# A change to a kernel

A Trainium2 kernel in raw Bass. Each change is traced through the code before it is run; then its result is given, and at the end why.

## The inputs

From the reference program:

~~~python
D_MODEL = 2048
BATCH = 1
SEQ = 1024
DEPTH = 1
D_MIX = D_MODEL
D_HGRN = D_MIX // 2
D_GLA = D_MIX - D_HGRN
HGRN_DK = 128
HGRN_HEADS = D_HGRN // HGRN_DK
HGRN_DV = D_HGRN // HGRN_HEADS
GLA_HEADS = 4
GLA_DK_TOTAL = D_GLA // 2
GLA_DK = GLA_DK_TOTAL // GLA_HEADS
GLA_DV = D_GLA // GLA_HEADS
GLA_GATE_RANK = 16
GLA_GATE_TAU = 16.0
PLE_DIM = 256
CHUNK = 64
EPS = 1e-6
IN_SPLITS = [D_HGRN, D_HGRN, D_HGRN, D_HGRN,
             GLA_DK_TOTAL, GLA_DK_TOTAL, D_GLA, D_GLA,
             GLA_GATE_RANK]
D_IN = sum(IN_SPLITS)
kernel_name = "hgrn2_gla_parallel_heads_ple"
_drawn_inputs = setup_inputs
def setup_inputs(seed: int = 0) -> dict:
    key = jax.random.key(seed)
    ks = jax.random.split(key, 16)
    f32 = jnp.float32
    nrm = lambda k, shape, s: (jax.random.normal(k, shape, f32) * s)
    gain = lambda k, shape: 1.0 + 0.02 * jax.random.normal(k, shape, f32)
    return {
        "x": jax.random.normal(ks[0], (BATCH, SEQ, D_MODEL), f32),
        "p": jax.random.normal(ks[1], (DEPTH, BATCH, SEQ, PLE_DIM), f32),
        "norm_mix_w": gain(ks[2], (DEPTH, D_MODEL)),
        "w_in": nrm(ks[3], (DEPTH, D_MODEL, D_IN), D_MODEL ** -0.5),
        "hgrn_lb": nrm(ks[4], (DEPTH + 1, D_HGRN), 0.1),
        "gla_gate_w2": nrm(ks[5], (DEPTH, GLA_GATE_RANK, GLA_DK_TOTAL), GLA_GATE_RANK ** -0.5),
        "gla_gate_b": nrm(ks[6], (DEPTH, GLA_DK_TOTAL), 0.01),
        "hgrn_norm_w": gain(ks[7], (DEPTH, D_HGRN)),
        "gla_norm_w": gain(ks[8], (DEPTH, D_GLA)),
        "w_out": nrm(ks[9], (DEPTH, D_MIX, D_MODEL), D_MIX ** -0.5),
        "ple_proj": nrm(ks[10], (DEPTH, PLE_DIM, D_MODEL), PLE_DIM ** -0.5),
        "ple_norm_w": gain(ks[11], (DEPTH, D_MODEL)),
        "ple_gate_norm_w": gain(ks[12], (DEPTH, D_MODEL)),
        "ple_gate_w": nrm(ks[13], (DEPTH, D_MODEL, D_MODEL), D_MODEL ** -0.5),
        "ple_gate_b": nrm(ks[14], (DEPTH, D_MODEL), 0.01),
        "final_norm_w": gain(ks[15], (D_MODEL,)),
    }
def setup_inputs(seed=0):
    import zlib
    import numpy as np
    out = dict(_drawn_inputs(seed))
    spreads = {}
    factors = {'norm_mix_w': 3.28,
     'hgrn_lb': 8.0,
     'gla_gate_b': 30.002,
     'hgrn_norm_w': 86.989,
     'gla_norm_w': 91.462,
     'ple_norm_w': 200.0,
     'ple_gate_norm_w': 64.0,
     'ple_gate_b': 200.0,
     'final_norm_w': 20.712}
    for name, (base, spread) in spreads.items():
        noise = np.random.default_rng([zlib.crc32(name.encode()), seed]).standard_normal(out[name].shape)
        drawn = base * np.exp(spread * noise) if base else spread * noise
        out[name] = __import__('jax').numpy.asarray(drawn.astype(out[name].dtype))
    for name, factor in factors.items():
        out[name] = (out[name] * factor).astype(out[name].dtype)
    return out
~~~

## The kernel

This version passes the check below. Parts that the changes do not touch are left out, as marked.

~~~python
from contextlib import ExitStack
import numpy as np
import concourse.bass as bass
from concourse import mybir
F32 = mybir.dt.float32
F32R = mybir.dt.float32r
U8 = mybir.dt.uint8
ALU = mybir.AluOpType
ACT = mybir.ActivationFunctionType
AX = mybir.AxisListType
P = 128
SEQ, D = 1024, 2048
KT = D // P
HALVES = 2
TH = SEQ // HALVES
C = 128
NC_ = TH // C
LEVELS = 7
NH, NG = 8, 4
HEADS = NH + NG
PLE = 256
RANK = 16
EPS = 1e-6
SCALE = float(P) ** -0.5
TAU = 16.0
LN_MIN = 1e-19
D_H = D // 2
SLABS_H, SLABS_G = 4, 6
I_SLABS = NH * SLABS_H + NG * SLABS_G
E_SLABS, E_TILES = 2, KT
O_SLAB = I_SLABS + E_SLABS
G_SLAB = O_SLAB + KT
SLABS = G_SLAB + KT
E_TILE = I_SLABS
O_TILE = E_TILE + E_TILES
G_TILE = O_TILE + KT
TILES = G_TILE + KT
assert SLABS % 2 == 0 and TILES % 2 == 0
SIGS = 3 * HEADS + KT
SIGMOIDS = 3 * NH + 2 * NG + KT
def slab_columns():
# ... lines 42 to 46 left out
    cols = []
    for n in range(NH):
        cols += [hi + n * P, hf + n * P, hq + n * P, hz + n * P]
    for m in range(NG):
        cols += [gv + 2 * m * P, gv + (2 * m + 1) * P, gk + m * P, gq + m * P,
                 gz + 2 * m * P, gz + (2 * m + 1) * P]
    return cols
class Steps:
    def __init__(self, eng, sem, spacer):
        self.eng, self.sem, self.n, self.spacer = eng, sem, 0, spacer
    def mark(self, ins):
        ins.then_inc(self.sem, 1)
        self.n += 1
    def wait(self):
        if self.n:
            self.eng.wait_ge(self.sem, self.n)
    def space(self):
        self.wait()
        self.mark(self.spacer())
    def fresh(self):
        self.space()
        if self.n:
            self.eng.wait_ge(self.sem, self.n)
            self.eng.sem_clear(self.sem)
            self.n = 0
def build(nc, x, x_feat, p, slabs, w_glr, w2, vec, lb_rows, masks, restart, ident_d, out, e_scratch):
    with ExitStack() as ctx:
        def sb(name, shape, dt=F32):
            return ctx.enter_context(nc.sbuf_tensor(name, shape, dt))
        def sem(name):
            return ctx.enter_context(nc.semaphore(name))
        act_hi = sb("act_hi", [P, KT, TH], F32R)
        act_lo = sb("act_lo", [P, KT, TH], F32R)
        feat = sb("feat", [P, KT, TH])
        w_hi = [sb(f"w_hi{i}", [P, 2, 1024], F32R) for i in range(2)]
        w_lo = [sb(f"w_lo{i}", [P, 2, 1024], F32R) for i in range(2)]
        w_raw = [sb(f"w_raw{j}", [P, 1024]) for j in range(2)]
        work = sb("work", [P, 22, TH])
        def unit(i, n=1):
            v = work[:, i:i + n, :]
            return v.rearrange("p n t -> p (n t)")
        v_feat = unit(0, 2)
        q_t, k_t, b_t = unit(2), unit(3), unit(4)
# ... lines 90 to 144 left out
        def bank(name):
            return ctx.enter_context(nc.psum_tensor(name, [P, 512], F32))
        acc = [bank("acc0"), bank("acc1")]
        lv_ps = [bank("lv0"), bank("lv1")]
        so_ps = [bank("so0"), bank("so1")]
# ... lines 150 to 156 left out
        raw_loaded = [sem("raw_loaded0"), sem("raw_loaded1")]
        w_hi_ready, w_lo_ready = sem("w_hi_ready"), sem("w_lo_ready")
        act_hi_ready, act_lo_ready = sem("act_hi_ready"), sem("act_lo_ready")
        xt_ready = sem("xt_ready")
        xss_ready, xvar_ready, xy0_ready, xn_ready = (sem(s) for s in ("xss_ready", "xvar_ready", "xy0_ready", "xn_ready"))
# ... lines 162 to 164 left out
        h1_ready, g_arg = sem("h1_ready"), sem("g_arg")
        acc_ready = sem("acc_ready")
        acc_free = [sem("acc_free0"), sem("acc_free1")]
        sp_ready, ls_ready, sig_ready = sem("sp_ready"), sem("ls_ready"), sem("sig_ready")
# ... lines 169 to 194 left out
        def tile_done(h, o):
            return h * TILES + (o + 3)
        def tile_free(h, half_no):
            return h * (TILES // 2) + (half_no + 2)
        block = ctx.enter_context(nc.Block())
        @block.sync
        def _(sp):
# ... lines 202 to 207 left out
            def load_constants():
                for dst, src in ((lb_sb[:, :, :], lb_rows), (w2_sb[0:2 * RANK, :], w2),
                                 (mask_f32, masks), (restart_sb[:, :], restart)):
                    sp.dma_start(dst, src).then_inc(const_loaded, 16)
                sp.dma_start(glr_raw, w_glr).then_inc(glrw_loaded, 16)
            def load_slab(h, s):
                g = h * SLABS + s
                for j in range(2):
                    sp.wait_ge(w_lo_ready, g * 2 + (j + 1))
                    sp.dma_start(w_raw[j][:, :], slabs[bass.ds(s, 1), j, :, :].rearrange("o p n -> (o p) n")
                                 ).then_inc(raw_loaded[j], 16)
            def store_out(h, n):
                sp.wait_ge(f_scaled, h * KT + (n + 1))
                sp.dma_start(out[h, n], feat[:, n, :]).then_inc(out_stored, 16)
            for h in range(HALVES):
                first_slabs = 5
                for s in range(first_slabs):
                    load_slab(h, s)
                    if h == 0 and s == 0:
                        load_constants()
                    if h and s >= 3:
                        for n in (range(8) if s == 3 else range(8, 16)):
                            store_out(h - 1, n)
# ... lines 231 to 236 left out
                def store_e(e):
                    sp.wait_ge(acc_free[e % 2], tile_free(h, (E_TILE + e) // 2))
                    sp.dma_start(e_scratch[e], e_buf[e % 2]).then_inc(e_stored[e % 2], 16)
# ... lines 240 to 245 left out
                def load_x_tile(i, par, wait):
                    if wait:
                        sp.wait_ge(acc_free[par], tile_free(h, i + (O_TILE // 2 - 1)))
                    sp.dma_start(xt_sb[par], x_feat[h, bass.ds(i * 2 + par, 1), :, :].rearrange("o p n -> (o p) n")
                                 ).then_inc(xb_loaded[par], 16)
                load_x_tile(0, 0, False)
                load_x_tile(0, 1, False)
                load_slab(h, O_SLAB + 2)
                with sp.Fori(0, (KT - 2) // 2) as i:
# ... lines 255 to 257 left out
                sp.wait_ge(h_added, h * KT + KT)
                def load_e(c, par, wait):
                    if wait:
                        sp.wait_ge(e_used, h * KT + (c - 1))
                    sp.dma_start(e_in[par], e_scratch[bass.ds(c, 1), :, :].rearrange("o p n -> (o p) n")
                                 ).then_inc(e_loaded[par], 16)
                load_e(0, 0, False)
                load_e(1, 1, False)
                load_slab(h, G_SLAB + 1)
                for c in range(2, 6):
                    load_slab(h, G_SLAB + c)
                    load_e(c, c % 2, True)
                    if h < HALVES - 1:
                        sp.dma_start(x_in[:, c - 2, :], x[h + 1, c - 2]).then_inc(x_loaded[c - 2], 16)
                with sp.Fori(2, (KT - 2) // 2) as i:
                    for par in range(2):
                        load_slab(h, i * 2 + (G_SLAB + 2 + par))
                        load_e(i * 2 + (2 + par), par, True)
            for n in range(16):
                store_out(HALVES - 1, n)
            sp.wait_ge(out_stored, HALVES * KT * 16)
        @block.gpsimd
        def _(pool):
            for s, credit in ((w_lo_ready, 2), (acc_ready, 2), (acc_free[0], 1), (acc_free[1], 1),
                              (ls_ready, 1), (o_copied, 1), (y_ready, 1), (masked, 2)):
                pool.sem_inc(s, credit)
            with pool.Fori(0, HALVES * SLABS // 2) as i:
                for par in range(2):
                    for j in range(2):
                        pool.wait_ge(w_hi_ready, i * 4 + (2 * par + j + 1))
                        nc.gpsimd.tensor_tensor(w_lo[par][:, j, :], w_raw[j][:, :],
                                                w_hi[par][:, j, :].bitcast(F32), ALU.subtract
                                                ).then_inc(w_lo_ready, 1)
        @block.tensor
        def _(pe):
            def passes(ps, lhs_hi, lhs_lo, rhs_hi, rhs_lo, start, stop):
                nc.tensor.matmul(ps, lhs_lo, rhs_hi, start=start, stop=False)
                nc.tensor.matmul(ps, lhs_hi, rhs_lo, start=False, stop=False)
                return nc.tensor.matmul(ps, lhs_hi, rhs_hi, start=False, stop=stop)
            def slab(h, s, par, half_no, hooks=None, act_from=None, last_use=False,
                     ends_first=False):
                hooks = hooks or {}
                pe.wait_ge(acc_free[par], h * (TILES // 2) + (half_no + 1))
                g = h * SLABS + s
                order = [KT - 2, KT - 1] + list(range(KT - 2)) if ends_first else list(range(KT))
                for step, k in enumerate(order):
                    if step % 8 == 0:
                        half = 1 if ends_first else step // 8
                        pe.wait_ge(w_hi_ready, g * 2 + (half + 1))
                        pe.wait_ge(w_lo_ready, g * 2 + (half + 3))
                    if act_from is not None:
                        pe.wait_ge(act_hi_ready, h * (3 * KT) + (act_from + k + 1))
                        pe.wait_ge(act_lo_ready, h * (3 * KT) + (act_from + k + 1))
                    cols = slice((k % 8) * P, (k % 8 + 1) * P)
                    last = passes(acc[par][:, :], w_hi[par][:, k // 8, cols], w_lo[par][:, k // 8, cols],
                                  act_hi[:, k, :], act_lo[:, k, :], step == 0, step == KT - 1)
                    if step == KT - 1:
                        last.then_inc(acc_ready, 1)
                    elif last_use and k % 4 == 3:
                        last.then_inc(act_free, 1)
                    if step in hooks:
                        hooks[step]()
            def v_transpose(R, nb, h, half_no):
                pe.wait_ge(glrt_ready, h + 1)
                pe.wait_ge(acc_free[nb - 1], tile_free(h, half_no))
                pe.wait_ge(y_ready, R + 1)
                for vb in range(nb):
                    for c in range(NC_):
                        last = nc.tensor.transpose((tr_ps, ms_ps)[vb][:, c * P:(c + 1) * P],
                                                   v_feat[:, vb * TH + c * C:vb * TH + (c + 1) * C], ident[:, :])
                last.then_inc(vtr_ready, 1)
            def k_transpose(R):
                pe.wait_ge(kt_ready, R + 1)
                pe.wait_ge(v_ready, R + 1)
                for c in range(NC_):
                    last = nc.tensor.transpose(tr_ps[:, c * P:(c + 1) * P], kt[:, c * C:(c + 1) * C], ident[:, :])
                last.then_inc(kttr_ready, 1)
                pe.wait_ge(qk_ready, R + 1)
                for c in range(NC_):
                    last = nc.tensor.matmul(ms_ps[:, c:c + 1], qk[:, c * C:(c + 1) * C], ones[:, 0:1],
                                            start=True, stop=True)
                last.then_inc(dgps_ready, 1)
            def so_view(nb, c):
                return so_ps[(c * nb) // NC_][:, (c * nb) % NC_ * P:((c * nb) % NC_ + nb) * P]
            def state_update(R, nb):
                pe.wait_ge(ktpos_ready, R + 1)
                pe.wait_ge(o_copied, R + 1)
                for c in range(NC_):
                    last = nc.tensor.matmul(so_view(nb, c), kt_pos[:, c * P:(c + 1) * P],
                                            v_pos[:, c * nb * P:(c + 1) * nb * P], start=True, stop=True)
                last.then_inc(su_ready, 1)
            def level(R, l):
                pe.wait_ge(lv_in, R * LEVELS + (l + 1))
                pe.wait_ge(masked, R * LEVELS + (l + 1))
                s = 1 << l
                for c in range(NC_):
                    xc = x_lv[l % 2][:, c * C:(c + 1) * C]
                    upper = xc.rearrange("p (n two s) -> p n two s", two=2, s=s)[:, :, 1, :]
                    last = nc.tensor.matmul(lv_ps[l % 2][:, c * 64:(c + 1) * 64].rearrange("p (n s) -> p n s", s=s),
                                            xc, upper, start=True, stop=True)
                last.then_inc(lv_ready, 1)
            def readout(R, nb):
                pe.wait_ge(masked, R * LEVELS + (LEVELS + 2))
                pe.wait_ge(s_ready, R + 1)
                pe.wait_ge(qb_ready, R + 1)
                for c in range(NC_):
                    nc.tensor.matmul(so_view(nb, c), attn[:, c * C:(c + 1) * C],
                                     v_pos[:, c * nb * P:(c + 1) * nb * P], start=True, stop=False)
                    last = nc.tensor.matmul(so_view(nb, c), qb[:, c * C:(c + 1) * C],
                                            s_in[:, c * nb * P:(c + 1) * nb * P], start=False, stop=True)
                last.then_inc(o_ready, 1)
            def o_transpose(R, nb, logit_no=None):
                pe.wait_ge(on_ready, R + 1)
                if logit_no is not None:
                    pe.wait_ge(ls_ready, logit_no)
                for vb in range(nb):
                    for c in range(NC_):
                        last = nc.tensor.transpose((tr_ps, ms_ps)[vb][:, c * P:(c + 1) * P],
                                                   on_pos[:, (c * nb + vb) * P:(c * nb + vb + 1) * P], ident[:, :])
                last.then_inc(ontr_ready, 1)
            def gate_logits(R, m):
                pe.wait_ge(dg_ready, R)
                pe.wait_ge(hv_ready, R + 1)
                nc.tensor.matmul(ms_ps[:, :], w2_now[0:2 * RANK, :], glr_t[0:2 * RANK, :],
                                 start=True, stop=True).then_inc(logit_ready, 1)
            def levels(R, ls):
                return {k: (lambda l=l: level(R, l)) for k, l in ls}
            def hgrn_iteration(h, n, rec, first_hooks=None):
                r0 = h * HEADS + n
                hooks = first_hooks or [{}, {}, {}, {}]
                if rec:
                    R = r0 - 1
# ... lines 390 to 394 left out
                for j in range(SLABS_H):
                    slab(h, n * SLABS_H + j, j % 2, n * 2 + j // 2, hooks[j],
                         0 if (not rec and j == 0) else None)
            def gla_iteration(h, m, rec_nb, last=False):
                r0 = h * HEADS + (m + NH)
                R = r0 - 1
# ... lines 401 to 405 left out
                def own_v():
                    v_transpose(r0, 2, h, m * 3 + NH * SLABS_H // 2)
# ... lines 408 to 416 left out
                for j in range(SLABS_G):
                    slab(h, m * SLABS_G + (NH * SLABS_H + j), j % 2,
                         m * 3 + (NH * SLABS_H // 2 + j // 2), hooks[j],
                         last_use=last and j == SLABS_G - 1, ends_first=last and j == SLABS_G - 1)
            pe.wait_ge(first_loaded, 16 * 2)
            pe.wait_ge(const_ready, 1)
            ring = [lv_ps[0], lv_ps[1], so_ps[0], so_ps[1], tr_ps]
            def transpose_x(h, k):
                if k >= len(ring):
                    pe.wait_ge(act_lo_ready, h * (3 * KT) + (k - len(ring) + 1))
                    pe.wait_ge(act_hi_ready, h * (3 * KT) + (k - len(ring) + 1))
                elif k == 0:
                    pe.wait_ge(xn_ready, h * 4 + 4)
                for t in range(4):
                    last = nc.tensor.transpose(ring[k % len(ring)][:, t * P:(t + 1) * P],
                                               x_in[:, t, k * P:(k + 1) * P], ident[:, :])
                last.then_inc(xt_ready, 1)
            def row_sums(h):
                pe.wait_ge(g2_ready, h * KT + KT)
                nc.tensor.matmul(ms_ps[:, :], ones[:, :], sq_sum[:, :], start=True, stop=True).then_inc(fsum_ready, 1)
            def glr_product(h):
                if h:
                    pe.wait_ge(fvar_ready, h)
                pe.wait_ge(glrw_ready, 1)
                for k in range(KT):
                    nc.tensor.matmul(ms_ps[:, :], glr_all[:, k * 2 * RANK:k * 2 * RANK + P], act_lo[:, k, :], start=(k == 0), stop=False)
                    last = nc.tensor.matmul(ms_ps[:, :], glr_all[:, k * 2 * RANK:k * 2 * RANK + P], act_hi[:, k, :], start=False, stop=(k == KT - 1))
                last.then_inc(glr_ready, 1)
            for k in range(len(ring)):
                transpose_x(0, k)
            for h in range(HALVES):
                hooks = [{k: (lambda k=k: transpose_x(h, k + len(ring))) for k in range(KT - len(ring))},
                         {15: lambda: glr_product(h)}, {}, {}]
                if h:
                    hooks[1][6] = lambda: row_sums(h - 1)
                hgrn_iteration(h, 0, False, hooks)
                with pe.Fori(1, NH) as n:
                    hgrn_iteration(h, n, True)
# ... lines 455 to 458 left out
                R = h * HEADS + (HEADS - 1)
# ... lines 460 to 462 left out
                for e in range(E_TILES):
                    s, par, o = I_SLABS + e // 8, e % 2, E_TILE + e
                    if e % 8 == 0:
                        pe.wait_ge(w_hi_ready, (h * SLABS + s) * 2 + 2)
                        pe.wait_ge(w_lo_ready, (h * SLABS + s) * 2 + 4)
                    pe.wait_ge(acc_free[par], h * (TILES // 2) + (o // 2 + 1))
                    cols = slice((e % 8) * P, (e % 8 + 1) * P)
                    for k in range(2):
                        last = passes(acc[par][:, :], w_hi[s % 2][:, k, cols], w_lo[s % 2][:, k, cols],
                                      act_hi[:, KT - 2 + k, :], act_lo[:, KT - 2 + k, :], k == 0, k == 1)
                    last.then_inc(acc_ready, 1)
                    if e in hooks:
                        hooks[e]()
                def e_rows():
                    pe.wait_ge(y_ready, h * HEADS + (HEADS + 1))
                    pe.wait_ge(e_added, h * E_TILES + E_TILES)
                    nc.tensor.matmul(ms_ps[:, :], ones[:, :], sq_sum[:, :], start=True, stop=True).then_inc(rows_ready, 1)
                def o_pair(i, first=False, last=False):
                    for par in range(2):
                        c = i * 2 + par
                        hooks = {}
                        if first and par == 0:
                            hooks[1] = lambda: o_transpose(R, 2)
                            hooks[8] = e_rows
                        slab(h, c + O_SLAB, par, i + O_TILE // 2, hooks,
                             KT if (first and par == 0) else None, last and par == 1)
                o_pair(0, True)
                with pe.Fori(1, KT // 2 - 1) as i:
                    o_pair(i)
                o_pair(KT // 2 - 1, last=True)
                def g_pair(i, first=False, last=False):
                    for par in range(2):
                        hooks = {}
                        if first and par == 0:
                            def h_rows():
                                pe.wait_ge(h_added, h * KT + KT)
                                pe.wait_ge(rvar_ready, h * 2 + 1)
                                nc.tensor.matmul(ms_ps[:, :], ones[:, :], sq_sum[:, :], start=True,
                                                 stop=True).then_inc(rows_ready, 1)
                            hooks = {11: h_rows}
                        if last and par == 1 and h < HALVES - 1:
                            hooks = {k + 10: (lambda k=k: transpose_x(h + 1, k)) for k in range(len(ring))}
                        slab(h, i * 2 + (G_SLAB + par), par, i + G_TILE // 2, hooks,
                             2 * KT if (first and par == 0) else None, last and par == 1)
                g_pair(0, True)
                with pe.Fori(1, KT // 2 - 1) as i:
# ... lines 509 to 512 left out
        def _(act):
            st = Steps(act, act_steps, lambda: nc.scalar.copy(act_dummy[:, :], vecs[:, 0:1]))
            A = nc.scalar.activation
            act.preload_act_table_set("natural_log_exp_and_others")
            def split_weights(h, s, par, prev_tile, js=(0, 1)):
                act.wait_ge(acc_ready, h * TILES + (prev_tile + 3))
                g = h * SLABS + s
                for j in js:
                    act.wait_ge(raw_loaded[j], g * 16 + 16)
                    nc.scalar.copy(w_hi[par][:, j, :], w_raw[j][:, :]).then_inc(w_hi_ready, 1)
            def softplus(h, no, src, ready_sem, ready_val, bias=None):
                act.wait_ge(ready_sem, ready_val)
                act.wait_ge(ls_ready, h * SIGS + (no + 1))
                st.mark(A(t1, src, ACT.Abs) if bias is None else A(t1, src, ACT.Abs, bias=bias))
                st.wait()
                st.mark(A(t1, t1, ACT.Exp, scale=-1.0))
                st.wait()
                A(t1, t1, ACT.Ln, bias=1.0).then_inc(sp_ready, 1)
            def sigmoid(h, no):
                act.wait_ge(ls_ready, h * SIGS + (no + 2))
                A(t2, t2, ACT.Exp).then_inc(sig_ready, 1)
            def wait_act_free(h, stage_no, k):
                if k % 4 == 0:
                    if k < 12:
                        act.wait_ge(act_free, h * 10 + stage_no * 3 + (k // 4 + 2))
                    else:
                        act.wait_ge(acc_ready, tile_done(h, (E_TILE, G_TILE, TILES)[stage_no] - 1))
            def p_high(h):
                act.wait_ge(act_free, h * 10 + 1)
                act.wait_ge(p_loaded, h * 16 + 16)
                for k in range(2):
                    nc.scalar.copy(act_hi[:, KT - 2 + k, :], p_raw[:, k * TH:(k + 1) * TH]).then_inc(pT_hi, 1)
            def y_high(h, k):
                wait_act_free(h, 0, k)
                nc.scalar.copy(act_hi[:, k, :], feat[:, k, :]).then_inc(act_hi_ready, 1)
            def rec_decays(R):
                act.wait_ge(kt_arg, R + 1)
                A(kt, kt, ACT.Exp).then_inc(kt_exp, 1)
                A(qb, b_t, ACT.Exp).then_inc(qb_exp, 1)
                A(e_last, b_t[:, C - 1:TH:C], ACT.Exp).then_inc(elast_ready, 1)
            def rec_level(R, l):
                act.wait_ge(lv_arg, R * LEVELS + (l + 1))
                A(x_lv[l % 2], x_lv[l % 2], ACT.Exp).then_inc(lv_exp, 1)
            def k_copy(R):
                act.wait_ge(kttr_ready, R + 1)
                nc.scalar.copy(kt_pos, tr_ps[:, :]).then_inc(ktpos_ready, 1)
                act.wait_ge(dgps_ready, R + 1)
                nc.scalar.copy(diag, ms_ps[:, 0:NC_]).then_inc(dg_ready, 1)
            def v_copy_feat(h, o, par, vb):
                act.wait_ge(acc_ready, tile_done(h, o))
                A(v_feat[:, vb * TH:(vb + 1) * TH], acc[par][:, :], ACT.Copy).then_inc(acc_free[par], 1)
            def v_copy(R, nb):
                act.wait_ge(vtr_ready, R + 1)
                v = v_pos[:, 0:NC_ * nb * P].rearrange("p (c b n) -> p c b n", b=nb, n=P)
                for vb in range(nb):
                    ins = nc.scalar.copy(v[:, :, vb, :], (tr_ps, ms_ps)[vb][:, :].rearrange("p (c n) -> p c n", n=P))
                    ins.then_inc(v_ready, 1) if vb == nb - 1 else st.mark(ins)
            def o_rsqrt(R):
                act.wait_ge(ovar_ready, R + 1)
                st.mark(A(o_tmp, o_var, ACT.Ln))
                st.wait()
                A(o_r, o_tmp, ACT.Exp, scale=-0.5).then_inc(oy0_ready, 1)
            def o_squares(R, nb, then_rsqrt=True):
                act.wait_ge(o_copied, R + 2)
                for c in range(NC_):
                    ins = A(junk[:, c * nb * P:(c + 1) * nb * P], on_pos[:, c * nb * P:(c + 1) * nb * P],
                            ACT.Square, accum_out=o_ss[:, c:c + 1])
                    ins.then_inc(oss_ready, 1) if c == NC_ - 1 else st.mark(ins)
                if then_rsqrt:
                    o_rsqrt(R)
            def f_gate(h, n):
                softplus(h, n * 3, acc[1][:, :], acc_ready, tile_done(h, n * SLABS_H + 1))
                sigmoid(h, n * 3)
                act.wait_ge(f_ready, h * NH + (n + 1))
                A(t2, t2, ACT.Ln).then_inc(g_ready, 1)
            def hgrn_iteration(h, n):
                r0 = h * HEADS + n
                R = r0 - 1
# ... lines 591 to 613 left out
            def gla_iteration(h, m, rec_nb, last=False):
                r0 = h * HEADS + (m + NH)
                R = r0 - 1
# ... lines 617 to 663 left out
            def x_square(c, last):
                st.wait()
                ins = A(ms_ps[:, :], work[:, bass.ds(c, 1), :].rearrange("p o n -> p (o n)"), ACT.Square,
                        accum_out=x_ss[:, bass.ds(c, 1)])
                ins.then_inc(xss_ready, 1) if last else st.mark(ins)
            def x_rsqrt(no, ts=slice(0, 4)):
                act.wait_ge(xvar_ready, no + 1)
                st.mark(A(x_tmp[:, ts], x_var[:, ts], ACT.Ln))
                st.wait()
                A(x_r[:, ts], x_tmp[:, ts], ACT.Exp, scale=-0.5).then_inc(xy0_ready, 1)
            def g_gate(h, i, par):
                no = i * 2 + (3 * HEADS + par)
                softplus(h, no, g_t, g_arg, h * KT + (i * 2 + par + 1))
                sigmoid(h, no)
                act.wait_ge(g2_sum, h * KT + (i * 2 + par + 1))
                A(t1, g_t, ACT.Square).then_inc(g2_sq, 1)
            def f_rsqrt(h):
                act.wait_ge(fvar_ready, h + 1)
                st.mark(A(f_y0, f_var, ACT.Ln))
                st.wait()
                A(f_y0, f_y0, ACT.Exp, scale=-0.5).then_inc(fy0_ready, 1)
# ... lines 685 to 698 left out
            for h in range(HALVES):
                for k in range(KT):
                    if h:
                        wait_act_free(h - 1, 2, k)
                    act.wait_ge(xt_ready, h * KT + (k + 1))
                    A(act_hi[:, k, :], ring[k % 5][:, :], ACT.Copy, scale=nmix[:, k:k + 1]).then_inc(act_hi_ready, 1)
                split_weights(h, 1, 1, -1)
                if h == 0:
# ... lines 707 to 736 left out
                R = h * HEADS + (HEADS - 1)
                sg = 3 * HEADS - 1
                rec_level(R, 5)
                for e in range(E_TILES):
                    par = e % 2
                    act.wait_ge(acc_ready, tile_done(h, E_TILE + e))
                    if e >= 2:
                        act.wait_ge(e_stored[par], h * 128 + 16 * (e // 2))
                        act.wait_ge(e_added, h * E_TILES + (e - 1))
                    A(sq_e[par], acc[par][:, :], ACT.Square).then_inc(e_sq, 1)
                    nc.scalar.copy(e_buf[par], acc[par][:, :]).then_inc(acc_free[par], 1)
                    if e == 1:
                        rec_level(R, 6)
# ... lines 750 to 773 left out
                act.wait_ge(y_ready, h * HEADS + (HEADS + 1))
                act.wait_ge(acc_ready, tile_done(h, O_TILE - 1))
                for k in range(KT - 2, KT):
                    nc.scalar.copy(act_hi[:, k, :], feat[:, k, :]).then_inc(act_hi_ready, 1)
                def h_square(i, par):
                    act.wait_ge(acc_free[par], tile_free(h, i + O_TILE // 2))
                    A((t1, t2)[par], h_sb[par], ACT.Square).then_inc(h_sq, 1)
                def o_split(i, par):
                    split_weights(h, i * 2 + (O_SLAB + 1 + par), 1 - par, i * 2 + (O_TILE - 1 + par))
                def split_h(k):
                    wait_act_free(h, 1, k)
                    act.wait_ge(h1_ready, h * KT + min(k + 1, KT))
                    A(act_hi[:, k, :], feat[:, k, :], ACT.Copy, scale=pgn[:, k:k + 1]).then_inc(act_hi_ready, 1)
                o_split(0, 0)
                rv = h * 2 + 1
# ... lines 789 to 806 left out
                def g_split(i, par):
                    split_weights(h, i * 2 + (G_SLAB + 1 + par), 1 - par, i * 2 + (G_TILE - 1 + par))
# ... lines 809 to 814 left out
                more = h < HALVES - 1
                def g_pair(i, squares=False, last_squares=False):
                    for par in range(2):
                        g_split(*((i, 1) if par == 0 else (i + 1, 0)))
                        g_gate(h, i, par)
                        if squares:
                            for a in range(2):
                                x_square(i * 4 + (par * 2 + a - 8), last_squares and (par, a) == (1, 1))
# ... lines 823 to 842 left out
        def _(vec_e):
            v = nc.vector
            st = Steps(vec_e, vec_steps, lambda: v.memset(vec_dummy[:, :], 0.0))
            def newton(r, y0, var, tmp):
                st.mark(v.tensor_tensor(tmp, y0, y0, ALU.mult))
                st.wait()
                st.mark(v.tensor_tensor(tmp, tmp, var, ALU.mult))
                st.wait()
                st.mark(v.tensor_scalar(tmp, tmp, -0.5, 1.5, ALU.mult, ALU.add))
                st.wait()
                return v.tensor_tensor(r, y0, tmp, ALU.mult)
            def log_sigmoid(h, no, src):
                vec_e.wait_ge(sp_ready, h * SIGS + (no + 1))
                st.wait()
                v.scalar_tensor_tensor(out=t2, in0=src, scalar=0.0, in1=t1, op0=ALU.min, op1=ALU.subtract
                                       ).then_inc(ls_ready, 1)
            def silu(h, sig_no, dst, src, scale, par):
                vec_e.wait_ge(sig_ready, h * SIGMOIDS + (sig_no + 1))
                v.scalar_tensor_tensor(out=dst, in0=src, scalar=scale, in1=t2, op0=ALU.mult, op1=ALU.mult
                                       ).then_inc(acc_free[par], 1)
            def rec_begin(R):
                b3 = b_t.rearrange("p (c n) -> p c n", n=C)
                st.wait()
                v.tensor_tensor(kt.rearrange("p (c n) -> p c n", n=C), b3[:, :, C - 1:C].to_broadcast([P, NC_, C]),
                                b3, ALU.subtract).then_inc(kt_arg, 1)
                v.tensor_tensor(qk, q_t, k_t, ALU.mult).then_inc(qk_ready, 1)
            def halves_of(t, l):
                b4 = t.rearrange("p (n two s) -> p n two s", two=2, s=1 << l)
                return b4[:, :, 0, :], b4[:, :, 1, :]
            def level_arg(R, l):
                s = 1 << l
                blo, bup = halves_of(b_t, l)
                xlo, xup = halves_of(x_lv[l % 2], l)
                mid = blo[:, :, s - 1:s].to_broadcast([P, TH // (2 * s), s])
                st.mark(v.tensor_tensor(xlo, mid, blo, ALU.subtract))
                v.tensor_tensor(xup, bup, mid, ALU.subtract).then_inc(lv_arg, 1)
            def level_mul(R, l):
                vec_e.wait_ge(lv_exp, R * LEVELS + (l + 1))
                xlo, xup = halves_of(x_lv[l % 2], l)
                klo, _ = halves_of(k_t, l)
                _, qup = halves_of(q_t, l)
                st.mark(v.tensor_tensor(xlo, xlo, klo, ALU.mult))
                v.tensor_tensor(xup, xup, qup, ALU.mult).then_inc(lv_in, 1)
            def mask_level(R, l):
                vec_e.wait_ge(lv_ready, R * LEVELS + (l + 1))
                s = 1 << l
                st.space()
                st.wait()
                v.copy_predicated(halves_of(attn, l)[1], mask_sb[:, l, :].rearrange("p (n s) -> p n s", s=s),
                                  lv_ps[l % 2][:, 0:TH // 2].rearrange("p (n s) -> p n s", s=s)
                                  ).then_inc(masked, 1)
            def decayed(R):
                vec_e.wait_ge(kt_exp, R + 1)
                v.tensor_tensor(kt, kt, k_t, ALU.mult).then_inc(kt_ready, 1)
                vec_e.wait_ge(qb_exp, R + 1)
                v.tensor_tensor(qb, qb, q_t, ALU.mult).then_inc(qb_ready, 1)
            def state_chain(R, nb, state):
                w = nb * P
                st.mark(v.tensor_copy(s_in[:, 0:w], state))
                vec_e.wait_ge(su_ready, R + 1)
                vec_e.wait_ge(elast_ready, R + 1)
                for c in range(NC_):
                    st.wait()
                    dst = s_in[:, (c + 1) * w:(c + 2) * w] if c < NC_ - 1 else state
                    ps = so_ps[(c * nb) // NC_][:, (c * nb) % NC_ * P:((c * nb) % NC_ + nb) * P]
                    ins = v.scalar_tensor_tensor(out=dst, in0=s_in[:, c * w:(c + 1) * w], scalar=e_last[:, c:c + 1],
                                                 in1=ps, op0=ALU.mult, op1=ALU.add)
                    st.mark(ins) if c < NC_ - 1 else ins.then_inc(s_ready, 1)
            def o_copy(R, nb):
                w = nb * P
                vec_e.wait_ge(o_ready, R + 1)
                vec_e.wait_ge(dg_ready, R + 1)
                for c in range(NC_):
                    ps = so_ps[(c * nb) // NC_][:, (c * nb) % NC_ * P:((c * nb) % NC_ + nb) * P]
                    ins = v.scalar_tensor_tensor(out=on_pos[:, c * w:(c + 1) * w], in0=v_pos[:, c * w:(c + 1) * w],
                                                 scalar=diag[:, c:c + 1], in1=ps, op0=ALU.mult, op1=ALU.add)
                    st.mark(ins) if c < NC_ - 1 else ins.then_inc(o_copied, 1)
            def o_variance(R, nb):
                vec_e.wait_ge(oss_ready, R + 1)
                v.tensor_scalar(o_var, o_ss, 1.0 / (nb * P), EPS, ALU.mult, ALU.add).then_inc(ovar_ready, 1)
            def o_norm(R, nb, variance=True):
                w = nb * P
                if variance:
                    o_variance(R, nb)
                vec_e.wait_ge(oy0_ready, R + 1)
                st.mark(newton(o_r, o_r, o_var, o_tmp))
                st.wait()
                for c in range(NC_):
                    ins = v.tensor_scalar(on_pos[:, c * w:(c + 1) * w], on_pos[:, c * w:(c + 1) * w],
                                          o_r[:, c:c + 1], None, ALU.mult)
                    st.mark(ins) if c < NC_ - 1 else ins.then_inc(on_ready, 1)
            def y_out(R, nb, k0, norm_col):
                vec_e.wait_ge(ontr_ready, R + 1)
                for vb in range(nb):
                    dst = feat[:, bass.ds(k0 + vb, 1), :].rearrange("p o n -> p (o n)")
                    ins = v.scalar_tensor_tensor(out=dst, in0=(tr_ps, ms_ps)[vb][:, :],
                                                 scalar=hv_rec[:, norm_col + vb:norm_col + vb + 1],
                                                 in1=zs[:, vb * TH:(vb + 1) * TH], op0=ALU.mult, op1=ALU.mult)
                    st.mark(ins) if vb < nb - 1 else ins.then_inc(y_ready, 1)
            def head_constants(r0, r, w2_m=None):
                st.wait()
                st.mark(v.tensor_copy(hv_rec[:, 0:3], hv_now[:, 0:3]))
                st.wait()
                if w2_m is not None:
                    st.mark(v.tensor_copy(w2_now[0:2 * RANK, :], w2_sb[0:2 * RANK, bass.ds(w2_m * P, P)]))
                v.tensor_copy(hv_now[:, 0:3], head_vec[:, bass.ds(r * 3, 3)]).then_inc(hv_ready, 1)
            ring = [lv_ps[0], lv_ps[1], so_ps[0], so_ps[1], tr_ps]
            def x_factors(no, ts=slice(0, 4)):
                vec_e.wait_ge(xss_ready, no + 1)
                st.mark(v.tensor_reduce(x_var[:, ts], x_ss.rearrange("p (t a) -> p t a", a=4)[:, ts, :], AX.X, ALU.add))
                st.wait()
                v.tensor_scalar(x_var[:, ts], x_var[:, ts], 1.0 / D, EPS, ALU.mult, ALU.add).then_inc(xvar_ready, 1)
                vec_e.wait_ge(xy0_ready, no + 1)
                st.mark(newton(x_r[:, ts], x_r[:, ts], x_var[:, ts], x_tmp[:, ts]))
                st.wait()
            def x_scale(t):
                v.tensor_scalar(x_in[:, t, :], x_in[:, t, :], x_r[:, t:t + 1], None, ALU.mult).then_inc(xn_ready, 1)
            def f_gate(h, n):
                log_sigmoid(h, n * 3, acc[1][:, :])
                vec_e.wait_ge(sig_ready, h * SIGMOIDS + (n * 3 + 1))
                v.tensor_scalar(t2, t2, hv_now[:, 1:2], hv_now[:, 0:1], ALU.mult, ALU.add).then_inc(acc_free[1], 1)
                vec_e.wait_ge(acc_free[1], tile_free(h, n * 2))
                st.mark(v.tensor_scalar(k_t, t2, -1.0, 1.0, ALU.mult, ALU.add))
                st.wait()
                v.tensor_scalar(t2, t2, LN_MIN, None, ALU.max).then_inc(f_ready, 1)
            def decay_sum(h, n):
                vec_e.wait_ge(g_ready, h * NH + (n + 1))
                st.mark(v.tensor_tensor_scan(b_t, restart_sb[:, :], t2, 0.0, ALU.mult, ALU.add))
            def q_gate(h, n):
                log_sigmoid(h, n * 3 + 1, acc[0][:, :])
                silu(h, n * 3 + 1, q_t, acc[0][:, :], SCALE, 0)
                vec_e.wait_ge(acc_free[0], tile_free(h, n * 2 + 1))
            def g_first(h, i, par):
                c = i * 2 + par
                gv = gv_now[:, par, :]
                st.mark(v.tensor_copy(gv[:, 0:3], g_vec[:, bass.ds(c * 3, 3)]))
                vec_e.wait_ge(acc_ready, tile_done(h, c + G_TILE))
                v.tensor_tensor(g_t, acc[par][:, :], r_h[:, :], ALU.mult).then_inc(acc_free[par], 1)
                vec_e.wait_ge(acc_free[par], tile_free(h, i + G_TILE // 2))
                v.tensor_scalar(g_t, g_t, gv[:, 0:1], None, ALU.add).then_inc(g_arg, 1)
            def g_rest(h, i, par):
                c = i * 2 + par
# ... lines 985 to 1001 left out
            def f_factors(h):
                vec_e.wait_ge(fsum_ready, h + 1)
                v.tensor_scalar(f_var, ms_ps[:, :], 1.0 / D, EPS, ALU.mult, ALU.add).then_inc(fvar_ready, 1)
                vec_e.wait_ge(fy0_ready, h + 1)
                st.mark(newton(f_r, f_y0, f_var, f_tmp))
                st.wait()
            def f_scale(h, ns):
                for n in ns:
                    v.tensor_tensor(feat[:, n, :], feat[:, n, :], f_r, ALU.mult).then_inc(f_scaled, 1)
            def rec_first(h, R, z_no, z_sig, z_dst):
                decayed(R)
                level_arg(R, 0)
                level_mul(R, 0)
                log_sigmoid(h, z_no, acc[1][:, :])
                silu(h, z_sig, z_dst, acc[1][:, :], 1.0, 1)
                level_arg(R, 1)
                level_mul(R, 1)
            def next_level(R, l):
                mask_level(R, l)
                level_arg(R, l + 2)
                level_mul(R, l + 2)
            def hgrn_iteration(h, n):
                r0 = h * HEADS + n
                R = r0 - 1
# ... lines 1026 to 1040 left out
            def y_low(h, k):
                vec_e.wait_ge(act_hi_ready, h * (3 * KT) + (KT + k + 1))
                v.tensor_tensor(act_lo[:, k, :], feat[:, k, :], act_hi[:, k, :].bitcast(F32), ALU.subtract
                                ).then_inc(act_lo_ready, 1)
            def gla_iteration(h, m, rec_nb, last=False):
                r0 = h * HEADS + (m + NH)
                R = r0 - 1
# ... lines 1048 to 1056 left out
                vec_e.wait_ge(lv_in, R * LEVELS + LEVELS)
                vec_e.wait_ge(acc_ready, tile_done(h, s + 2))
                v.tensor_copy(k_t, acc[0][:, :]).then_inc(acc_free[0], 1)
                for l in (LEVELS - 2, LEVELS - 1):
                    mask_level(R, l)
# ... lines 1062 to 1069 left out
                st.mark(v.tensor_scalar(b_t, b_t, 1.0 / TAU, None, ALU.mult))
                vec_e.wait_ge(acc_ready, tile_done(h, s + 3))
                v.tensor_scalar(q_t, acc[1][:, :], SCALE, None, ALU.mult).then_inc(acc_free[1], 1)
                o_copy(R, rec_nb)
                o_norm(R, rec_nb)
                if last:
                    vec_e.wait_ge(acc_free[1], tile_free(h, half + 1))
                    rec_begin(r0)
                    decayed(r0)
# ... lines 1079 to 1088 left out
                silu(h, sig, zs[:, 0:TH], acc[0][:, :], 1.0, 0)
                vec_e.wait_ge(acc_free[0], tile_free(h, half + 2))
                if last:
                    for k in range(4):
# ... lines 1093 to 1129 left out
            for h in range(HALVES):
                for k in range(KT):
                    vec_e.wait_ge(act_hi_ready, h * (3 * KT) + (k + 1))
                    v.scalar_tensor_tensor(out=act_lo[:, k, :], in0=ring[k % 5][:, :], scalar=nmix[:, k:k + 1],
                                           in1=act_hi[:, k, :].bitcast(F32), op0=ALU.mult, op1=ALU.subtract
                                           ).then_inc(act_lo_ready, 1)
                if h:
                    g_first(h - 1, KT // 2 - 1, 1)
# ... lines 1138 to 1166 left out
                R = h * HEADS + (HEADS - 1)
                st.mark(v.tensor_copy(hv_rec[:, 0:3], hv_now[:, 0:3]))
                for k in range(2):
                    vec_e.wait_ge(pT_hi, h * 2 + (k + 1))
                    v.tensor_tensor(act_lo[:, KT - 2 + k, :], p_raw[:, k * TH:(k + 1) * TH],
                                    act_hi[:, KT - 2 + k, :].bitcast(F32), ALU.subtract).then_inc(pT_lo, 1)
                vec_e.wait_ge(acc_ready, tile_done(h, I_SLABS - 1))
                vec_e.wait_ge(y_ready, R + 1)
                v.tensor_copy(z_last, acc[1][:, :]).then_inc(acc_free[1], 1)
                next_level(R, 3)
                st.mark(v.memset(sq_sum[:, :], 0.0))
# ... lines 1178 to 1209 left out
                def row_factors(no, dst):
                    vec_e.wait_ge(rows_ready, no)
                    v.tensor_scalar(t1, ms_ps[:, :], 1.0 / D, EPS, ALU.mult, ALU.add).then_inc(rvar_ready, 1)
                    st.mark(v.memset(sq_sum[:, :], 0.0))
                    vec_e.wait_ge(ry0_ready, no)
                    st.mark(newton(dst, t2, t1, g_t))
                    st.wait()
                row_factors(h * 2 + 1, r_e[:, :])
                st.fresh()
                def h_tile(i, par):
                    c = i * 2 + par
                    vec_e.wait_ge(acc_ready, tile_done(h, c + O_TILE))
                    vec_e.wait_ge(xb_loaded[par], h * 128 + (i * 16 + 16))
                    v.tensor_tensor(h_sb[par], acc[par][:, :], xt_sb[par], ALU.add).then_inc(acc_free[par], 1)
                    vec_e.wait_ge(acc_free[par], tile_free(h, i + O_TILE // 2))
                    v.tensor_copy(feat[:, bass.ds(c, 1), :].rearrange("p o n -> p (o n)"), h_sb[par]
                                  ).then_inc(h1_ready, 1)
                    vec_e.wait_ge(h_sq, h * KT + (c + 1))
                    v.tensor_tensor(sq_sum[:, :], sq_sum[:, :], (t1, t2)[par], ALU.add).then_inc(h_added, 1)
                    vec_e.wait_ge(h_added, h * KT + (c + 1))
                def h_low(k):
                    vec_e.wait_ge(act_hi_ready, h * (3 * KT) + (2 * KT + k + 1))
                    v.scalar_tensor_tensor(out=act_lo[:, k, :], in0=feat[:, k, :], scalar=pgn[:, k:k + 1],
                                           in1=act_hi[:, k, :].bitcast(F32), op0=ALU.mult, op1=ALU.subtract
                                           ).then_inc(act_lo_ready, 1)
                with vec_e.Fori(0, KT // 2 - 1) as i:
                    for par in range(2):
# ... lines 1237 to 1245 left out
                def g_tile(i, par):
                    g_first(h, i, par)
                    g_rest(h, i, par)
# ... lines 1249 to 1264 left out
def level_masks():
    j = np.arange(C)[:, None]
    out = np.zeros((C, LEVELS, NC_, C // 2), np.float32)
    for l in range(LEVELS):
        s = 1 << l
        u = np.arange(C // 2)[None, :]
        block = u // s
        out[:, l, :, :] = ((j // (2 * s) == block) & (j % (2 * s) < s))[:, None, :]
    return out.reshape(C, LEVELS * NC_ * C // 2)
def kernel(**inputs):
# ... lines 1275 to 1278 left out
    def slab_of(w, c0):
        return w[:, c0:c0 + P].reshape(2, KT // 2, P, P).transpose(0, 2, 1, 3).reshape(2, P, 1024)
# ... lines 1281 to 1285 left out
    def by_tile(w):
        return w.reshape(-1, P).T
# ... lines 1288 to 1311 left out
    aps = [nc.dram_tensor(f"in_{k}", v.shape, mybir.dt.from_np(v.dtype), kind="ExternalInput").ap() for k, v in arrays.items()]
    out = nc.dram_tensor("out", (HALVES, KT, P, TH), F32, kind="ExternalOutput").ap()
    e_scratch = nc.dram_tensor("e_scratch", (E_TILES, P, TH), F32, kind="Internal").ap()
# ... lines 1315 to 1318 left out
~~~

## The check

Each version is built for the chip and then run in the instruction-level simulator with its race detector on. The run must end, and the outputs must be finite and agree with the reference within bounds. A version can fail by a data race, a semaphore race, a deadlock, NaN or inf, wrong values, a read of memory that it has not written, or a refusal by the build. The simulator fills memory that was never written with NaN and refuses most reads of bytes that still belong to an earlier tile.

## Change 1, to the kernel above

~~~diff
--- before.py
+++ after.py
@@ -300,6 +300,9 @@
                 pe.wait_ge(acc_free[par], h * (TILES // 2) + (half_no + 1))
                 g = h * SLABS + s
                 order = [KT - 2, KT - 1] + list(range(KT - 2)) if ends_first else list(range(KT))
+                if not last_use:
+                    slab_by_parts(h, g, par, hooks, act_from)
+                    return
                 for step, k in enumerate(order):
                     if step % 8 == 0:
                         half = 1 if ends_first else step // 8
@@ -317,6 +320,32 @@
                         last.then_inc(act_free, 1)
                     if step in hooks:
                         hooks[step]()
+            def slab_by_parts(h, g, par, hooks, act_from):
+                for half in range(2):
+                    rows = range(8 * half, 8 * half + 8)
+                    pe.wait_ge(w_hi_ready, g * 2 + (half + 1))
+                    for k in rows:
+                        cols = slice((k % 8) * P, (k % 8 + 1) * P)
+                        if act_from is not None:
+                            pe.wait_ge(act_hi_ready, h * (3 * KT) + (act_from + k + 1))
+                            pe.wait_ge(act_lo_ready, h * (3 * KT) + (act_from + k + 1))
+                        nc.tensor.matmul(acc[par][:, :], w_hi[par][:, half, cols], act_lo[:, k, :],
+                                         start=k == 0, stop=False)
+                        nc.tensor.matmul(acc[par][:, :], w_hi[par][:, half, cols], act_hi[:, k, :],
+                                         start=False, stop=False)
+                        step = 8 * half + 2 * (k % 8) // 3
+                        if 2 * (k % 8) % 3 != 1 and step in hooks:
+                            hooks.pop(step)()
+                    pe.wait_ge(w_lo_ready, g * 2 + (half + 3))
+                    for k in rows:
+                        cols = slice((k % 8) * P, (k % 8 + 1) * P)
+                        last = nc.tensor.matmul(acc[par][:, :], w_lo[par][:, half, cols], act_hi[:, k, :],
+                                                start=False, stop=k == KT - 1)
+                        if k == KT - 1:
+                            last.then_inc(acc_ready, 1)
+                        step = 8 * half + 5 + (k % 8 + 1) // 3
+                        if (k % 8 == 7 or k % 3 == 0) and step in hooks:
+                            hooks.pop(step)()
             def v_transpose(R, nb, h, half_no):
                 pe.wait_ge(glrt_ready, h + 1)
                 pe.wait_ge(acc_free[nb - 1], tile_free(h, half_no))
~~~

### Trace

1. The diff, hunk by hunk.
   - Hunk 1 is in PE `slab`. After `order` is formed, every call with `last_use` false goes to `slab_by_parts(h, g, par, hooks, act_from)` and returns.
   - Hunk 2 adds `slab_by_parts`. It touches `acc[par]`, `w_hi[par]`, `w_lo[par]`, `act_hi`, `act_lo` and the semaphores `w_hi_ready`, `w_lo_ready`, `act_hi_ready`, `act_lo_ready` and `acc_ready`. It also maps hook keys to new places through `hooks.pop(step)`. No buffer, bank or semaphore is added.

2. Which calls are diverted? `last_use` is true only for the last slab of the final `gla_iteration` and for par 1 of the last o and g pairs. `ends_first` and `last_use` are set by the same expression in `gla_iteration`, so no diverted slab needs the 14, 15, 0.. order. The `act_free` increments belong to `last_use` slabs only, so none is lost. The wait `pe.wait_ge(acc_free[par], ...)` stands above the new branch and is kept.

3. Is the accumulation group whole? The order for half 0 is eight pairs `w_hi*act_lo`, `w_hi*act_hi`, then eight `w_lo*act_hi`, and the same again for half 1. `start=k == 0` falls on the first matmul only, and `stop=k == KT - 1` on the last `w_lo` one. That gives 48 products, the same three per k as `passes`. The reordering changes fp32 rounding only. Each output is [128, 512] fp32, one bank, and the operands are F32R as before. The hooks write other banks (`lv_ps`, `so_ps`, `tr_ps`, `ms_ps`), so they do not clear the bits of `acc[par]`. This closes.

4. Are the weights ready and still held? For g = 0, half 0, the first part reads `w_hi` after `w_hi_ready >= 1`, and the second reads `w_lo` after `w_lo_ready >= 3` (credit 2 plus one). Half 1 waits for 2 and 4. The slots are reused only after `act.wait_ge(acc_ready, h * TILES + (prev_tile + 3))`. `acc_ready` is attached to the very last matmul, and the Trainium skill's TensorE page states that MATMULs complete in program order. So both reads of a slot are over when ACT rewrites `w_hi`, and Pool rewrites `w_lo` only after the `w_hi_ready` of that split. This closes.

5. Are the activation operands ready in the second part? There `act_hi[:, k, :]` is read without a wait, but the first part of the same half waited for `act_hi_ready >= ... k + 1` on every k of `rows` when `act_from` is given. Closed by those waits.

6. Which hook keys run in the first part? The test is `2 * (k % 8) % 3 != 1` with `step = 8 * half + 2 * (k % 8) // 3`. By hand, with kk = k % 8:
   - kk 0: step 0, remainder 0, runs.
   - kk 1: step 0, remainder 2, already popped.
   - kk 2: 4 // 3 = 1, 4 % 3 = 1, refused.
   - kk 3: step 2, remainder 0, runs.
   - kk 4: step 2, remainder 2, already popped.
   - kk 5: 10 // 3 = 3, 10 % 3 = 1, refused.
   - kk 6: step 4, remainder 0, runs.
   - kk 7: step 4, remainder 2, already popped.
   
   Keys 1 and 3 have kk 2 and kk 5 as their only carriers, and both are refused. In half 1 the same holds for keys 9 and 11.

7. Does the second part pick them up? Its step is `8 * half + 5 + (k % 8 + 1) // 3`, which gives 5, 5, 6, 6, 6, 7, 7, 7 in half 0 and 13 to 15 in half 1. Half 0 admits k = 0 (5), 3 (6), 6 and 7 (7). Half 1 admits k = 9 (13), 12 (14), 15 (15). So 5, 6, 7, 13, 14 and 15 run, and 1, 3, 9 and 11 are never issued anywhere. The late `glr_product` at key 15 is kept, after the whole of half 1.

8. Does any caller use a lost key? The first slab of each half of the sequence uses `hooks = [{k: (lambda k=k: transpose_x(h, k + len(ring))) for k in range(KT - len(ring))}, ...`, with keys 0 to 10. Keys 1, 3 and 9 are x tiles 6, 8 and 14, whose transposes are missing. `xt_ready` is incremented once per transpose: 5 before the loop, then 8 through hooks, 13 in all where 16 are expected.

9. Slab 0 of h = 0 by hand, `act_from = 0`. ACT makes k-tile k after `act.wait_ge(xt_ready, h * KT + (k + 1))`.
   - k 0: `act_hi_ready >= 1`; hook 0 issues tile 5, `xt_ready` 6.
   - k 3: hook 2 issues tile 7 after act counts >= 3, `xt_ready` 7. ACT's index 6 now passes and reads `ring[1]`, which still holds tile 1. The value is wrong but finite.
   - k 6: act count 7 is met; hook 4 issues tile 9, `xt_ready` 8.
   - k 7: act count 8 is met.
   - `w_lo` part: hooks 5, 6, 7 issue tiles 10, 11, 12, waiting for act counts 6, 7, 8; `xt_ready` 11.
   - k 8: act count 9 is met; hook 8 issues tile 13, `xt_ready` 12.
   - k 11: act count 12 is met; hook 10 issues tile 15 after act count 11, `xt_ready` 13.
   - k 12: act count 13 is met; key 10 is already popped.
   - k 13: `pe.wait_ge(act_hi_ready, 14)` needs ACT index 13, and that needs `xt_ready >= 14`. No further transpose comes before this point, because key 11 does not exist and the later ones stand behind the wait on PE.
   
   PE waits for ACT and ACT waits for PE. DVE stands at its own `act_hi_ready >= 14`.

10. Does a race come before this? Tile t is written after `act_lo_ready` and `act_hi_ready >= t - 4`, so the previous readers of `ring[t % 5]` are done. A reader of index k passes only at `xt_ready >= k + 1`; with increments missing, this comes no sooner than the write of tile k where that tile exists, and tile k + 5 waits for reader k. For missing tile 6, `ring[1]` is next written by tile 11, which waits for count 7. The DVE reader follows the ACT reader of the same bank through `act_hi_ready`. No unordered pair appears. The stale contents were written, so no unwritten read or NaN arises here.

11. Other lost keys, briefly. `hooks[1] = lambda: o_transpose(R, 2)` in `o_pair(0, True)` is dropped, so `ontr_ready` would lack an increment that `y_out` waits for, and `e_rows` at key 8 waits for `y_ready`. `hooks = {11: h_rows}` in `g_pair` is dropped too, so `rows_ready` would fall short. Both are later than the stop in step 9. The hooks in the omitted lines need not be known.

12. Weighing. The reordered products, slot reuse and operands close. The dropped hook keys are certain at build time and independent of schedule. The wrong finite values of tile 6 never reach an output, since the first slab cannot finish. The forecast is a hang in slab 0 of the first half, PE at `act_hi_ready >= 14` and ACT at `xt_ready >= 14`.

Verdict before the run: it deadlocks (chance of passing: 2 in 100).

### Result

The version deadlocked.

~~~text
DeadlockException: Deadlock detected!
simulate(): machine quiescent with 21 timeline(s) still parked — deadlock:
  core 0 I-6786: parked on SemWait { wait: SyncWait { sync_type: semaphore, id: 117, ant_name: Some("xt_ready"), wait_mode: sem_ge_imm, wait_value: Some(14), wait_reg: None }, receive_overhead_ns: 8 }
  core 0 I-717: parked on SemWait { wait: SyncWait { sync_type: semaphore, id: 113, ant_name: Some("w_hi_ready"), wait_mode: sem_ge_reg, wait_value: None, wait_reg: Some("Pool_tmp_714") }, receive_overhead_ns: 35 }
  core 0 I-73: parked on SemWait { wait: SyncWait { sync_type: semaphore, id: 114, ant_name: Some("w_lo_ready"), wait_mode: sem_ge_imm, wait_value: Some(5), wait_reg: None }, receive_overhead_ns: 0 }
  core 0 I-862: parked on SemWait { wait: SyncWait { sync_type: semaphore, id: 115, ant_name: Some("act_hi_ready"), wait_mode: sem_ge_imm, wait_value: Some(14), wait_reg: None }, receive_overhead_ns: 12 }
  core 0 I-9216: parked on SemWait { wait: SyncWait { sync_type: semaphore, id: 115, ant_name: Some("act_hi_ready"), wait_mode: sem_ge_imm, wait_value: Some(14), wait_reg: None }, receive_overhead_ns: 7 }
[cut]
~~~

## Trying a fix

Steps 6 to 9 found this: `xt_ready` >= 14 is ACT's wait, and the two `act_hi_ready` >= 14 waits are those of PE and DVE. The test `2 * (k % 8) % 3 != 1` refuses the sole carriers of keys 1, 3, 9 and 11. Since `pop` already prevents repeats, only that test must go.

~~~diff
--- before.py
+++ after.py
@@ -335,5 +335,5 @@
                                          start=False, stop=False)
                         step = 8 * half + 2 * (k % 8) // 3
-                        if 2 * (k % 8) % 3 != 1 and step in hooks:
+                        if step in hooks:
                             hooks.pop(step)()
                     pe.wait_ge(w_lo_ready, g * 2 + (half + 3))
~~~

Keys 0 to 4 now follow pairs 0, 2, 3, 5 and 6, and keys 8 to 12 the same pairs of half 1; the `w_lo` parts already carry the rest. Tiles 5 to 15 are thus each issued once, before their own k is needed, so `xt_ready` reaches 16. `o_transpose` and `h_rows` return as well. The remaining risk is a left-out hook whose earlier place matters, which is small because hooks carry their own waits and keep their order. Chance of passing: 93 in 100.

The patched version passed the check.

The pass confirms that removing the test restores the keys: the first slab ends and the later slabs run too. It cures the fault and keeps the whole change, diverting first slabs as well; it gives up nothing. The try's claim that hooks carry their own waits is a guess for the left-out lines, though the run raised nothing there. The patched version was not run on a chip.

## Why change 1 failed

The rule comes from the code: a wait for at least a count needs increments that add up to it, and one attached to an instruction that was never emitted can never come. Before the change the loop took `step` from 0 to 15 one by one and tested only `if step in hooks`, so each key from 0 to 15 was served.

A chip would hang too: the count can never be reached, and the Trainium skill's page on debugging hangs names unsatisfiable semaphore waits as a cause.

The trace in hindsight. The forecast was right. Steps 6 to 9 decided it: the admitted keys, the total of 13 and the stop at k = 13 recount exactly and hold. Step 3's claim about hook banks rests partly on hooks in left-out lines; the patched version keeps the product order and passes, which supports it. The later losses of step 11 (`o_transpose` on key 1, `h_rows` on key 11) follow from the code, but the failing run stopped before them. The patched version issues both.

To carry over. When a loop with callbacks keyed by step is reordered, list the keys that the new index arithmetic actually fires and compare them with every key that callers supply, then count the semaphore increments lost with any missing key.
